# A change to a kernel

A Trainium2 kernel in Tile. Each change is traced through the code before it is run; then its result is given, and at the end why.

## The inputs

From the reference program:

~~~python
D_MODEL = 1024
BATCH = 1
SEQ = 256
DEPTH = 2
GRID_W = 64
CTX_LEN = 256
HEAD_DIM = 64
ATTN_WIDTH = D_MODEL // 2
N_Q_HEADS = ATTN_WIDTH // HEAD_DIM
N_KV_HEADS = N_Q_HEADS // 4
GQA_GROUP = N_Q_HEADS // N_KV_HEADS
KV_WIDTH = N_KV_HEADS * HEAD_DIM
POOL_WINDOWS = (2, 4, 8, 16)
N_POOL_GROUPS = len(POOL_WINDOWS)
POOL_WIDTH = D_MODEL // 4
POOL_GROUP = POOL_WIDTH // N_POOL_GROUPS
N_FOURIER_GROUPS = 4
FOURIER_WIDTH = D_MODEL // 4
FOURIER_GROUP = FOURIER_WIDTH // N_FOURIER_GROUPS
MIX_WIDTH = ATTN_WIDTH + POOL_WIDTH + FOURIER_WIDTH
Q_END = ATTN_WIDTH
K_END = Q_END + KV_WIDTH
KV_END = K_END + KV_WIDTH
POOL_END = KV_END + POOL_WIDTH
IN_WIDTH = POOL_END + FOURIER_WIDTH
D_FF = -(-8 * D_MODEL // (3 * 256)) * 256
Q_BLOCK = 128
ROPE_THETA = 10000.0
EPS = 1e-6
CONV_WIDTH = 512
CONV_K = 31
N_HEADS = 8
QK_DIM = 64
V_DIM = 2 * QK_DIM
ATTN_WIDTH_2 = N_HEADS * V_DIM
QK_COLS = N_HEADS * 2 * QK_DIM
D_FF_2 = 4 * D_MODEL
ROPE_BASE = 10000.0
CONV_OFF = 0
def setup_inputs(seed=0):
    out = dict(first_inputs(seed))
    for name, value in second_inputs(seed + 1).items():
        if name != "x":
            out[name + "_2"] = value
    return out
def setup_inputs(seed=0):
    import zlib
    import numpy as np
    out = dict(_drawn_inputs(seed))
    spreads = {}
    factors = {'b_ada': 2.813,
     'g_mix': 5.12,
     'g_ffn': 3.017,
     'q_gain': 8.0,
     'k_gain': 8.0,
     'pool_scale': 7.207,
     'norm1_g_2': 8.0,
     'b_gate_2': 64.0,
     'q_norm_g_2': 28.929,
     'k_norm_g_2': 25.067,
     'lam_q_2': 3.752,
     'lam_k_2': 3.771,
     'attn_norm_g_2': 64.0,
     'b_dw_2': 64.0,
     'conv_ln_g_2': 64.0,
     'conv_ln_b_2': 64.0,
     'norm2_g_2': 6.733}
    for name, (base, spread) in spreads.items():
        noise = np.random.default_rng([zlib.crc32(name.encode()), seed]).standard_normal(out[name].shape)
        drawn = base * np.exp(spread * noise) if base else spread * noise
        out[name] = __import__('jax').numpy.asarray(drawn.astype(out[name].dtype))
    for name, factor in factors.items():
        out[name] = (out[name] * factor).astype(out[name].dtype)
    return out
~~~

## The kernel

This version passes the check below. Parts that the changes do not touch are left out, as marked.

~~~python
import math
from contextlib import ExitStack
import numpy as np
import concourse.bass as bass
import concourse.tile as tile
from concourse import mybir
from concourse.masks import make_identity
from concourse._compat import with_exitstack
F32 = mybir.dt.float32
F32R = mybir.dt.float32r
AF = mybir.ActivationFunctionType
ALU = mybir.AluOpType
AX = mybir.AxisListType
PSUM = bass.MemoryType.PSUM
P = 128
D = 1024
# ... lines 17 to 37 stand in the diff
            "ti": (pool("ti", 8), 16),
            "th": (pool("th", 8), 16),
            "ta": (pool("ta", 24), 16),
        }
        self.psum = {n: pool("ps" + n, b, space=PSUM) for n, b in
                     (("mm", 3), ("S", 2), ("T", 1), ("po", 1), ("ms", 1))}
# ... lines 44 to 49 stand in the diff
    def sb(self, tag, w=None, dt=F32):
        pool, n = self.pools[tag]
        t = pool.tile([P, n], dt, tag=tag, name=self.nm(tag))
        return t if w is None else t[:, :w]
    def act(self, w=None, dt=F32):
        return self.sb("act", w, dt)
    def ps(self, tag):
        return self.psum[tag].tile([P, 512], F32, tag=tag, name=self.nm("p" + tag))
    def const(self, shape, s, dt=F32):
        return self.cp.tile(shape, dt, tag=s, name=s)
    def layer(self, shape, s, **k):
# ... lines 61 to 81 stand in the diff
                hi.append(h[:, i * 256 : (i + 1) * 256])
                lo.append(l[:, i * 256 : (i + 1) * 256])
# ... lines 84 to 90 stand in the diff
        n = len(hi)
# ... lines 92 to 107 stand in the diff
        nc = self.nc
        hi, lo = self.wunits(src)
        xh, xl = xs
        n = len(hi)
        for pr in pairs:
            bank = self.ps("mm")
            for jj in range(2):
                o = bank[:, jj * 256 : jj * 256 + 256]
                t = slice((2 * pr + jj) * P, (2 * pr + jj + 1) * P)
                for k in range(n):
                    nc.tensor.matmul(o, lhsT=xh[k][:, t], rhs=hi[k], start=(k == 0), stop=False)
                    nc.tensor.matmul(o, lhsT=xh[k][:, t], rhs=lo[k], start=False, stop=False)
                    nc.tensor.matmul(o, lhsT=xl[k][:, t], rhs=hi[k], start=False, stop=(k == n - 1))
            evac(pr, bank)
    def split(self, hi, lo, src):
        self.nc.scalar.copy(hi, src)
        self.nc.vector.tensor_tensor(lo, src, hi.bitcast(F32), op=ALU.subtract)
    def split_act(self, src, dst, ch, nT):
        x, l = self.act(dt=F32R), self.act(dt=F32R)
        self.split(x, l, src)
        for b in range(len(ch)):
            dst[0].append(x[:, b * nT : (b + 1) * nT])
            dst[1].append(l[:, b * nT : (b + 1) * nT])
    def rpow(self, ss, w, inv, tag):
        m = self.sb(tag, w)
        self.nc.vector.tensor_scalar(m, ss, inv, EPS, op0=ALU.mult, op1=ALU.add)
        r = self.sb(tag, w)
        self.nc.gpsimd.tensor_tensor(r, m, self.mhalf[:, :w], op=ALU.pow)
        return r
    def setup(self):
        nc = self.nc
        self.ident = self.const([P, P], "ident")
        make_identity(nc, self.ident)
# ... lines 141 to 146 left out
        self.xT = [self.const([P, 512], f"xT{k}") for k in range(KC)]
        self.cv = {}
    def cond(self, sfx):
        nc, a = self.nc, self.a
        stg = self.sb("tmp")
        nc.gpsimd.dma_start(stg[0:8, 0:P], a["c" + sfx].rearrange("b (k p) -> (b k) p", p=P))
        nc.gpsimd.dma_start(stg[8:16, 0:P], a["c_ctx" + sfx].rearrange("(k p) -> k p", p=P))
        ps = self.ps("ms")
        nc.tensor.transpose(ps[:, :16], stg[:16, :P], self.ident[:16, :16])
# ... lines 156 to 158 left out
        nc.scalar.activation(t, c, AF.Tanh, scale=0.5)
        u = self.sb("ti")
        nc.vector.scalar_tensor_tensor(u, t, 1.0, c, op0=ALU.add, op1=ALU.mult)
        cv = self.layer([P, KC, 32], "cv", bufs=1)
        nc.gpsimd.memset(cv, 0.0)
        nc.vector.tensor_scalar(cv[:, :, 0:2], u.rearrange("p (s k) -> p k s", s=2), 0.5, None, op0=ALU.mult)
        self.cv[sfx] = cv
    def columns(self, name, parts):
        nc = self.nc
        stg = self.sb("tmp")
        n = 0
        for ap in parts:
            nc.gpsimd.dma_start(stg[n : n + ap.shape[0], 0:P], ap)
            n += ap.shape[0]
        ps = self.ps("ms")
        nc.tensor.transpose(ps[:, :n], stg[:n, :P], self.ident[:n, :n])
# ... lines 175 to 178 left out
        return ap.rearrange("(n p) -> n p", p=P)
    def ada_begin(self, sfx, i, bcol, g1, g2, h1, h2):
        A = self.layer([P, 48, 2], "ada")
        w = self.a["w_ada" + sfx][i]
        for u in (0, 4, 1, 5, 2, 6, 3, 7) + tuple(range(8, 24)):
            v = u // 4
            post = {1: ("sc", g1), 4: ("sc", g2), 2: ("ga", h1), 5: ("ga", h2)}.get(v)
            self.queue.append((A, u, w, sfx, bcol, post))
        return A
    def ada_step(self):
# ... lines 189 to 202 stand in the diff
        for t in range(2):
            nc.tensor.transpose(ps[:, 256 + t * P : 256 + (t + 1) * P], s[:, t * P : (t + 1) * P], self.ident)
        r = self.sb("ti", 4).rearrange("p (t s) -> p t s", s=2)
        nc.vector.tensor_reduce(r, ps[:, 256:].rearrange("p (t j q) -> p t q j", t=2, j=4)[:, :, 0:2, :],
                                axis=AX.X, op=ALU.add)
        o = A[:, 2 * u : 2 * u + 2, :]
        nc.vector.tensor_tensor(o, r, bcol[:, 2 * u : 2 * u + 2].unsqueeze(2).to_broadcast([P, 2, 2]), op=ALU.add)
        if post is None:
            return
        kind, v = post
        if kind == "sc":
            c = (2 * u) % 8
            nc.vector.scalar_tensor_tensor(o, o, 1.0, v[:, c : c + 2].unsqueeze(2).to_broadcast([P, 2, 2]),
                                           op0=ALU.add, op1=ALU.mult)
        elif v != 1.0:
            nc.vector.tensor_scalar(o, o, v, None, op0=ALU.mult)
    def tick(self, n=1):
        while n and self.queue:
            self.ada_step()
            n -= 1
    def need(self, A, units):
        while self.queue and any(q[0] is A and q[1] < units for q in self.queue):
# ... lines 225 to 238 stand in the diff
    def rstd_bcast(self, sq, nt, inv):
        nc = self.nc
        ss = self.ps("S")
        for j in range(nt):
            nc.tensor.matmul(ss[:, j : j + 1], lhsT=sq[:, j * P : (j + 1) * P], rhs=self.ones[:, 0:1],
                             start=True, stop=True)
        r = self.rpow(ss[:, :nt], nt, inv, "ti")
        R = self.ps("T")[:, : nt * P]
        for j in range(nt):
            nc.tensor.matmul(R[:, j * P : (j + 1) * P], lhsT=r[:, j : j + 1].to_broadcast([P, P]), rhs=self.ident,
                             start=True, stop=True)
        return R
    def sumsq(self, tiles, n):
        nc = self.nc
        acc = None
        for k, t in enumerate(tiles):
            sq = self.sb("tmp", n)
            nc.scalar.activation(sq, t[:, :n], AF.Square)
            if acc is None:
                acc = sq
            else:
                nc.vector.tensor_tensor(acc, acc, sq, op=ALU.add)
        return acc
    def norm(self, n, A, scb, shb):
        nc = self.nc
        R = self.rstd_bcast(self.sumsq(self.xT, n), n // P, 1.0 / D)
        hh, hl = [], []
        per = 512 // n
        for k in range(KC):
            if k % per == 0:
                h, l = self.act(dt=F32R), self.act(dt=F32R)
            t = self.sb("tmp", n)
            nc.vector.tensor_tensor(t, self.xT[k][:, :n], R, op=ALU.mult)
            for s in range(n // T):
                c = slice(s * T, (s + 1) * T)
                nc.scalar.activation(t[:, c], t[:, c], AF.Identity, bias=A[:, shb + k, s : s + 1],
                                     scale=A[:, scb + k, s : s + 1])
            o = slice((k % per) * n, (k % per + 1) * n)
            self.split(h[:, o], l[:, o], t)
            hh.append(h[:, o])
            hl.append(l[:, o])
        return hh, hl
    def residual(self, k0, ch, ps, A, gb, nT):
        for b, m in enumerate(ch):
            k = k0 + m
            for s in range(nT // T):
                c = slice(s * T, (s + 1) * T)
                self.nc.vector.scalar_tensor_tensor(self.xT[k][:, c], ps[:, b * nT + s * T : b * nT + (s + 1) * T],
                                                    A[:, gb + k, s : s + 1], self.xT[k][:, c],
                                                    op0=ALU.mult, op1=ALU.add)
# ... lines 289 to 302 left out
    def heads(self, ps, n, pr, tab, dup=1):
        nc = self.nc
        G, cs, sn, inner = tab
        w = 2 * n * 64
        out = self.sb("zo")
        z = self.sb("hd", w)
        t3 = lambda x: x.rearrange("p (t c) -> p t c", t=2)
        h3 = lambda x: x.rearrange("p (h d) -> p h d", d=64)
        h4 = lambda x: x.rearrange("p (t h d) -> p t h d", t=2, d=64)
        nc.scalar.copy(t3(z), ps)
        sq = self.sb("hd", w)
        nc.scalar.activation(sq, z, AF.Square)
        ss = self.sb("th", 2 * n)
        nc.vector.tensor_reduce(ss, h3(sq), axis=AX.X, op=ALU.add)
        r = self.rpow(ss, 2 * n, 1.0 / 64, "th")
        y = self.sb("hd", w)
        if pr == 0:
            nc.gpsimd.tensor_tensor(h4(y), h4(z), cs.unsqueeze(2).to_broadcast([P, 2, n, 64]), op=ALU.mult)
            for s in range(2):
                for o in range(32 // inner):
                    a = o * 2 * inner + s * inner
                    b = o * 2 * inner + (1 - s) * inner
                    nc.vector.tensor_tensor(h4(sq)[:, :, :, a : a + inner], h4(z)[:, :, :, b : b + inner],
                                            sn[:, :, a : a + inner].unsqueeze(2).to_broadcast([P, 2, n, inner]),
                                            op=ALU.mult)
            nc.vector.tensor_tensor(y, y, sq, op=ALU.add)
        else:
            nc.gpsimd.tensor_tensor(h3(y), h3(z), G.unsqueeze(1).to_broadcast([P, 2 * n, 64]), op=ALU.mult)
        if dup == 1:
            nc.vector.tensor_tensor(h3(out), h3(y), r.unsqueeze(2).to_broadcast([P, 2 * n, 64]), op=ALU.mult)
        else:
            nc.vector.tensor_tensor(out.rearrange("p (h u d) -> p h u d", u=dup, d=64),
                                    h3(y).unsqueeze(2).to_broadcast([P, 2 * n, dup, 64]),
                                    r.unsqueeze(2).unsqueeze(3).to_broadcast([P, 2 * n, dup, 64]), op=ALU.mult)
        return out
    def to_feat(self, zs, c):
        ps = self.ps("ms")
        n = len(zs) * T
        for j in range(2 * len(zs)):
            self.nc.tensor.transpose(ps[:, j * P : (j + 1) * P], zs[j // 2][:, (j % 2) * 256 + c * P :][:, :P], self.ident)
        t = self.act()
        self.nc.scalar.copy(t[:, :n], ps[:, :n])
        return t
    def softmax_raw(self, qT, kT, half, q0, k0):
        nc = self.nc
        nk = 512 - k0
        d = slice(half * 64, half * 64 + 64)
        S = self.ps("S")[:, :nk]
        nc.tensor.matmul(S, lhsT=qT[d, q0 : q0 + P], rhs=kT[d, k0:512], start=True, stop=True)
        mx = self.sb("ta", 1)
        nc.vector.tensor_reduce(mx, S, axis=AX.X, op=ALU.max)
        nm = self.sb("ta", 1)
        nc.vector.tensor_scalar(nm, mx, -0.125, None, op0=ALU.mult)
        p = self.sb("ap", nk)
        rs = self.sb("ta", 1)
        nc.scalar.activation(p, S, AF.Exp, bias=nm, scale=0.125, accum_out=rs)
        ri = self.sb("ta", 1)
        nc.vector.reciprocal(ri, rs)
        return p, ri
    def transpose_p(self, p):
        nk = p.shape[1]
        ps = self.ps("T")
# ... lines 365 to 370 stand in the diff
    def block1_params(self, i):
        a = self.a
        pc = self.columns("p1", [self.rows(a["b_ada"][i]), self.rows(a["g_mix"][i]), self.rows(a["g_ffn"][i]),
                                 self.rows(a["pool_scale"][i])])
        return pc, self.ada_begin("", i, pc, pc[:, 48:56], pc[:, 56:64], 1.0, 0.5)
    def block1(self, i, pc, A):
        nc, a = self.nc, self.a
        upd = i == 0
        nT = 512 if upd else T
        streams = [0, 1] if upd else [0]
        self.need(A, 8)
        tabq = self.rope_tables(self.rope1, a["q_gain"][i], 16)
        tabk = self.rope_tables(self.rope1, a["k_gain"][i], 16)
        h = self.norm(512, A, 8, 0)
        w = a["w_in"][i]
        V = self.act()
        zk = []
        def ev_kv(pr, ps):
            p3 = ps.rearrange("p (t c) -> p t c", t=2)
            nc.scalar.copy(V[:, pr * 256 : pr * 256 + 256].rearrange("p (t c) -> p t c", t=2), p3[:, :, 128:256])
# ... lines 391 to 419 stand in the diff
        wg, wd = a["w_gate_up"][i], a["w_down"][i]
        F = wg.shape[1] // 2
        f0 = 0
        for nb in (8, 8, 6):
            fa = ([], [])
            for pr in range(nb // 2):
                col = (f0 + 2 * pr) * P
                us = []
                def ev_g(ch, ps):
                    t = self.sb("tmp")
                    nc.scalar.activation(t, ps, AF.Tanh, scale=0.5)
                    nc.vector.scalar_tensor_tensor(t, t, 1.0, ps, op0=ALU.add, op1=ALU.mult)
                    us.append(t)
                def ev_u(ch, ps):
                    t = us.pop(0)
                    nc.vector.tensor_tensor(t, t, ps, op=ALU.mult)
                    self.split_act(t, fa, ch, nT)
                self.proj(wg[:, col : col + 256], f, nT, ev_g)
                self.proj(wg[:, F + col : F + col + 256], f, nT, ev_u)
            for c in range(4):
                self.proj(wd[f0 * P : (f0 + nb) * P, c * 256 : c * 256 + 256], fa, nT,
                          lambda ch, ps, c=c: self.residual(c * 2, ch, ps, A, 40, nT))
            f0 += nb
    def attend1(self, c, qT, kT, V, streams, m):
# ... lines 444 to 470 stand in the diff
        for g in range(2):
            self.nc.gpsimd.dma_start(wb[g * 64 : g * 64 + 64, g * 64 : g * 64 + 64], src[g])
        return wb
    def pool_mix(self, i, up, streams, m, scol):
        nc, a = self.nc, self.a
        n = len(streams) * T
        band = [self.act() for _ in range(4)]
        for t in range(2):
            for b in range(2):
                nc.gpsimd.dma_start(band[t * 2 + b], a["band"][t * P : (t + 1) * P, b * 512 : (b + 1) * 512])
        for c in range(2):
            ps = self.ps("ms")
            for s in streams:
                for t in range(2):
                    for g in range(2):
                        nc.tensor.matmul(ps[g * 64 : g * 64 + 64, s * T : (s + 1) * T],
                                         lhsT=up[s][:, t * 256 + c * P + g * 64 :][:, :64],
                                         rhs=band[t * 2 + c][:, g * T : (g + 1) * T], start=(t == 0), stop=(t == 1))
            d = self.sb("tmp", n)
# ... lines 490 to 493 left out
            nc.scalar.activation(d, py, AF.Copy, scale=scol[:, c : c + 1])
            x, l = self.act(n, F32R), self.act(n, F32R)
            self.split(x, l, d)
            m[0][4 + c], m[1][4 + c] = x, l
    def fourier_mix(self, i, uf, streams, m):
        nc, a = self.nc, self.a
        n = len(streams) * T
        dft = [self.act() for _ in range(2)]
        for t in range(2):
            nc.gpsimd.dma_start(dft[t], a["dft"][t * P : (t + 1) * P, :])
        dc = self.sb("po")
# ... lines 505 to 510 left out
            M = self.sb("po")
            nc.vector.tensor_copy(M, pm[:, :256])
            py = self.ps("po")[:, :n]
# ... lines 514 to 517 left out
                q = self.sb("tmp")
# ... lines 519 to 532 left out
    def block2(self, i, pc, wd, A):
        nc, a = self.nc, self.a
        upd = i == 0
        nT = 512 if upd else T
        ns = nT // T
# ... lines 538 to 543 left out
        bg, lng, lnb, ang = hb[:, 0:16], hb[:, 16:20], hb[:, 20:24], hb[:, 24:25]
        bdw = pc[:, 80:84]
        nc.vector.tensor_scalar(wd[:, :124], wd[:, :124], 0.5, None, op0=ALU.mult)
        tabq = self.rope_tables(self.rope2, a["q_norm_g_2"][i], 32)
        tabk = self.rope_tables(self.rope2, a["k_norm_g_2"][i], 32)
        lq, lk = self.sb("po", P), self.sb("po", P)
        nc.gpsimd.dma_start(lq, a["lam_q_2"][i].rearrange("c d -> (c d)").partition_broadcast(P))
        nc.gpsimd.dma_start(lk, a["lam_k_2"][i].rearrange("c d -> (c d)").partition_broadcast(P))
        nc.vector.tensor_tensor(lq, lq, lk, op=ALU.mult)
        l2 = self.sb("ti", 2)
        nc.vector.tensor_reduce(l2, lq.rearrange("p (c d) -> p c d", d=64), axis=AX.X, op=ALU.add)
        le = self.sb("ti", 2)
        nc.scalar.activation(le, l2, AF.Exp)
        lam = self.layer([P, 1], "lam")
        nc.vector.tensor_tensor(lam, le[:, 0:1], le[:, 1:2], op=ALU.subtract)
        nc.vector.tensor_scalar(lam, lam, lam_init, None, op0=ALU.add)
        h = self.norm(512, A, 8, 0)
        w = a["w_in_2"][i]
        zp, zc = [], [None] * 4
        def glu(cp):
            ts = []
            def ev_g(ch, ps):
                t = self.act()
                nc.scalar.activation(t, ps, AF.Tanh, scale=0.5)
                ts.append(t)
            def ev_a(ch, ps):
                z = ts.pop(0)
                nc.vector.scalar_tensor_tensor(z, z, 1.0, ps, op0=ALU.add, op1=ALU.mult)
                for b in range(len(ch)):
                    zp.append(z[:, b * nT : (b + 1) * nT])
            self.proj(w[:, 512 + cp * 256 : 512 + cp * 256 + 256], h, nT, ev_g)
            self.proj(w[:, cp * 256 : cp * 256 + 256], h, nT, ev_a)
        def tap(c, t):
            if zc[c] is None:
                zc[c] = self.act(nT)
            av = zc[c].rearrange("p (s q) -> p s q", q=T)
            zv = zp[c].rearrange("p (s q) -> p s q", q=T)
            wt = wd[:, t * 4 + c : t * 4 + c + 1]
            d = t - 15
            if d == 0:
                nc.vector.tensor_scalar(av, zv, wt, bdw[:, c : c + 1], op0=ALU.mult, op1=ALU.add)
                return
            lo, hi = max(0, -d), min(T, T - d)
            nc.vector.scalar_tensor_tensor(av[:, :, lo:hi], zv[:, :, lo + d : hi + d], wt, av[:, :, lo:hi],
                                           op0=ALU.mult, op1=ALU.add)
        glu(0)
        glu(1)
        for c in range(4):
# ... lines 592 to 618 stand in the diff
        for c in range(4):
            nc.tensor.matmul(M, lhsT=self.lnw, rhs=zc[c], start=(c == 0), stop=(c == 3))
        for c in range(4):
            nc.vector.tensor_tensor(zc[c], zc[c], M, op=ALU.subtract)
        R = self.rstd_bcast(self.sumsq(zc, n), n // P, 1.0 / 512)
        cm = ([], [])
        for c in range(4):
            y = zc[c]
            nc.vector.tensor_tensor(y, y, R, op=ALU.mult)
            nc.scalar.activation(y, y, AF.Identity, bias=lnb[:, c : c + 1], scale=lng[:, c : c + 1])
            t = self.sb("tmp", n)
            nc.scalar.activation(t, y, AF.Tanh)
            nc.vector.scalar_tensor_tensor(y, t, 1.0, y, op0=ALU.add, op1=ALU.mult)
            x, l = self.act(n, F32R), self.act(n, F32R)
# ... lines 633 to 661 stand in the diff
            self.split(x, l, f)
            ax[0].append(x)
            ax[1].append(l)
        m = ([], [])
        def ev_m(ch, ps):
            t, u = ga.pop(0), uc.pop(0)
            gated(t, ps)
            nc.vector.tensor_tensor(t, t, u, op=ALU.add)
            self.split_act(t, m, ch, nT)
        for cp in range(4):
            self.proj(a["w_attn_out_2"][i][:, cp * 256 : cp * 256 + 256], ax, nT, ev_m)
        self.need(A, 12)
        for c in range(4):
            self.proj(a["w_out_2"][i][:, c * 256 : c * 256 + 256], m, nT,
                      lambda ch, ps, c=c: self.residual(c * 2, ch, ps, A, 16, nT))
        self.need(A, 20)
        f = self.norm(nT, A, 32, 24)
        self.need(A, 24)
        w1, w2 = a["w_mlp1_2"][i], a["w_mlp2_2"][i]
        for b in range(4):
            fa = ([], [])
            def ev(ch, ps):
                t = self.sb("tmp")
                nc.scalar.activation(t, ps, AF.Relu)
                nc.gpsimd.tensor_tensor(t, t, t, op=ALU.mult)
                self.split_act(t, fa, ch, nT)
            for pr in range(4):
                self.proj(w1[:, b * 1024 + pr * 256 : b * 1024 + pr * 256 + 256], f, nT, ev)
            for c in range(4):
                self.proj(w2[b * 1024 : (b + 1) * 1024, c * 256 : c * 256 + 256], fa, nT,
# ... lines 692 to 733 stand in the diff
        self.cond("")
        p10 = self.block1_params(0)
        self.load_tokens(a["x"][0], 0)
        self.load_tokens(a["ctx"][0], T)
        ropes = []
        for n in ("rope_1", "rope_2"):
            c = self.const([P, 2, 2, 64], n)
            nc.gpsimd.dma_start(c, a[n].rearrange("r (t p) d -> p r t d", p=P))
            ropes.append((c[:, 0], c[:, 1]))
# ... lines 743 to 750 left out
        if STOP >= 3:
            self.load_tokens(a["ctx_2"][0], T)
# ... lines 753 to 756 left out
        for t in range(2):
            for kh in range(2):
                ps = self.ps("S")
                for k in range(4):
                    nc.tensor.transpose(ps[:, k * P : (k + 1) * P], self.xT[kh * 4 + k][:, t * P : (t + 1) * P], self.ident)
                o = self.sb("tmp")
                nc.scalar.copy(o, ps)
                nc.sync.dma_start(self.out[0, t * P : (t + 1) * P, kh * 512 : (kh + 1) * 512], o)
@with_exitstack
def two_block_kernel(ctx: ExitStack, tc: tile.TileContext, a: dict, out: bass.AP):
    Net(ctx, tc, a, out).run()
def shape_constants():
    L, HD, GW = 256, 64, 64
    t = np.arange(L)
    row, col = (t // GW).astype(np.float32), (t % GW).astype(np.float32)
    fr = np.power(np.float32(10000.0), -np.arange(16, dtype=np.float32) / np.float32(16))
    ar, ac = row[:, None] * fr, col[:, None] * fr
# ... lines 774 to 777 left out
    for g, w in enumerate((2, 4, 8, 16)):
        lo, hi = np.clip(t - w // 2, 0, L), np.clip(t + w - w // 2, 0, L)
# ... lines 780 to 782 left out
    ang = 2 * np.pi * (np.outer(t, t) % L) / L
    dft = np.concatenate([np.cos(ang), np.sin(ang)], 1)
    c = np.arange(HD)
    ang = 2 * np.pi * (np.outer(c, c) % HD) / HD
# ... lines 787 to 809 left out
~~~

## The check

Each version is built for the chip and then run in the instruction-level simulator with its race detector on. The run must end, and the outputs must be finite and agree with the reference within bounds. A version can fail by a data race, a semaphore race, a deadlock, NaN or inf, wrong values, a read of memory that it has not written, or a refusal by the build. The simulator fills memory that was never written with NaN and refuses most reads of bytes that still belong to an earlier tile. Tile gives a tile its slot at its first write; tiles of one tag take their slots in the order in which the code first writes them, while other ready work may be reordered; a deadlock over slots is found when the kernel is built. The race detector takes semaphore waits and drains, with what follows from them, as order. Queue order serves between TensorE's matmuls and transposes, except in the row-tile case below; on another engine it does not order a compute instruction's write after an earlier compute instruction's read, whatever the distance. It also counts as data races, when nothing orders them, two engines on one PSUM bank and 32-partition quadrant, reads included; two matmuls from different row tiles of one tiling mode into one bank and quadrant; and two Pool instructions in which different Q7 cores both read or both write the same 16 partitions, the cores being counted from each operand's start partition. A wait on an engine's compute instruction covers its earlier compute instructions. Most reads of SBUF or PSUM bytes last written under another tensor's name are refused, padding included.

## Change 1, to the kernel above

~~~diff
--- before.py
+++ after.py
@@ -17,21 +17,22 @@
 KC = 8
 T = 256
 EPS = 1e-6
-NACT = 43
+NACT = 42
 STOP = 4
+LAG = 2
 class Net:
     def __init__(self, ctx, tc, a, out):
         self.tc, self.nc, self.a, self.out = tc, tc.nc, a, out
         pool = lambda name, bufs, **k: ctx.enter_context(tc.tile_pool(name=name, bufs=bufs, **k))
         self.cp = pool("cp", 1)
-        self.raw = pool("raw", 2)
+        self.raw = pool("raw", 3)
         self.whp = pool("whp", 4)
         self.wlp = pool("wlp", 4)
         self.lay = pool("lay", 2)
         self.pools = {
             "act": (pool("act", NACT), 512),
-            "tmp": (pool("tmp", 6), 512),
-            "ap": (pool("ap", 7), 512),
+            "tmp": (pool("tmp", 5), 512),
+            "ap": (pool("ap", 11), 512),
             "hd": (pool("hd", 4), 512),
             "zo": (pool("zo", 3), 512),
             "po": (pool("po", 4), 256),
@@ -44,6 +45,8 @@
         self.n = 0
         self.queue = []
         self.bg = []
+        self.units = []
+        self.late = []
     def nm(self, s):
         self.n += 1
         return f"{s}_{self.n}"
@@ -61,21 +64,24 @@
         return self.lay.tile(shape, F32, tag=s, name=self.nm(s), **k)
     def soon(self):
         return self.tc.high_priority(100000)
+    def load(self, src):
+        m = src.shape[0] // P
+        raw = self.raw.tile([P, 1024], F32, tag="raw", name=self.nm("raw"))
+        self.nc.sync.dma_start(raw[:, : m * 256].rearrange("p (k n) -> p k n", n=256),
+                               src.rearrange("(k p) n -> p k n", p=P))
+        return raw
     def wunits(self, src):
         nc = self.nc
         kk = src.shape[0] // P
-        with self.soon():
-            raw = self.raw.tile([P, 2048], F32, tag="raw", name=self.nm("raw"))
-            rv = raw[:, : kk * 256].rearrange("p (k n) -> p k n", n=256)
-            nc.sync.dma_start(rv, src.rearrange("(k p) n -> p k n", p=P))
         hi, lo = [], []
         k = 0
         while k < kk:
             m = min(4, kk - k)
             with self.soon():
+                raw = self.load(src[k * P : (k + m) * P, :])
                 h = self.whp.tile([P, 1024], F32R, tag="wh", name=self.nm("wh"))
                 l = self.wlp.tile([P, 1024], F32R, tag="wl", name=self.nm("wl"))
-                r = raw[:, k * 256 : (k + m) * 256]
+                r = raw[:, : m * 256]
                 nc.scalar.copy(h[:, : m * 256], r)
                 nc.vector.tensor_tensor(l[:, : m * 256], r, h[:, : m * 256].bitcast(F32), op=ALU.subtract)
             for i in range(m):
@@ -84,7 +90,7 @@
             k += m
         self.tick()
         return hi, lo
-    def proj(self, src, xs, nT, evac):
+    def proj(self, src, xs, nT, evac, runs=None):
         nc = self.nc
         hi, lo = self.wunits(src)
         xh, xl = xs
@@ -92,16 +98,20 @@
         per = 512 // nT
         banks = [self.ps("mm") for _ in range(2 // per)]
         outs = [banks[i // per][:, (i % per) * nT : (i % per + 1) * nT] for i in range(2)]
-        step = 4 if per == 1 else n
-        for k0 in range(0, n, step):
+        if runs is None:
+            runs = [range(0, min(4, n)), range(4, n)]
+        order = [k for r in runs for k in r]
+        if per == 2:
+            runs = [order]
+        for run in runs:
             for i in range(2):
                 o = outs[i]
                 w = slice(i * P, (i + 1) * P)
-                for k in range(k0, min(n, k0 + step)):
+                for k in run:
                     a, b = xh[k][:, :nT], xl[k][:, :nT]
-                    nc.tensor.matmul(o, lhsT=hi[k][:, w], rhs=a, start=(k == 0), stop=False)
+                    nc.tensor.matmul(o, lhsT=hi[k][:, w], rhs=a, start=(k == order[0]), stop=False)
                     nc.tensor.matmul(o, lhsT=hi[k][:, w], rhs=b, start=False, stop=False)
-                    nc.tensor.matmul(o, lhsT=lo[k][:, w], rhs=a, start=False, stop=(k == n - 1))
+                    nc.tensor.matmul(o, lhsT=lo[k][:, w], rhs=a, start=False, stop=(k == order[-1]))
         for b, bank in enumerate(banks):
             evac(list(range(b * per, b * per + per)), bank)
     def projt(self, src, xs, pairs, evac):
@@ -189,14 +199,13 @@
         nc = self.nc
         A, u, w, sfx, bcol, post = self.queue.pop(0)
         with self.soon():
-            raw = self.raw.tile([P, 2048], F32, tag="raw", name=self.nm("raw"))
-            rv = raw.rearrange("p (k n) -> p k n", n=256)
-            nc.sync.dma_start(rv, w[:, u * 256 : (u + 1) * 256].rearrange("(k p) n -> p k n", p=P))
+            rv = [self.load(w[b * 512 : (b + 1) * 512, u * 256 : (u + 1) * 256]).rearrange("p (k n) -> p k n", n=256)
+                  for b in range(2)]
         ps = self.ps("ms")
         for i in range(2):
             for j in range(4):
                 k = 2 * j + i
-                nc.tensor.matmul(ps[32 * j : 32 * j + 32, :256], lhsT=self.cv[sfx][:, k, :], rhs=rv[:, k, :],
+                nc.tensor.matmul(ps[32 * j : 32 * j + 32, :256], lhsT=self.cv[sfx][:, k, :], rhs=rv[k // 4][:, k % 4, :],
                                  start=(i == 0), stop=(i == 1))
         s = self.sb("po")
         nc.vector.tensor_copy(s, ps[:, :256])
@@ -225,14 +234,16 @@
             self.ada_step()
     def load_tokens(self, src, c0):
         nc = self.nc
-        raw = self.raw.tile([P, 2048], F32, tag="raw", name=self.nm("xr"))
-        nc.sync.dma_start(raw.rearrange("p (t d) -> p t d", t=2), src.rearrange("(t p) d -> p t d", p=P))
+        raw = []
+        for t in range(2):
+            raw.append(self.raw.tile([P, 1024], F32, tag="raw", name=self.nm("xr")))
+            nc.sync.dma_start(raw[t], src[t * P : (t + 1) * P, :])
         for k in range(0, KC, 2):
             ps = self.ps("S")
             for kk in range(2):
                 for t in range(2):
                     o = (kk * 2 + t) * P
-                    nc.tensor.transpose(ps[:, o : o + P], raw[:, t * D + (k + kk) * P :][:, :P], self.ident)
+                    nc.tensor.transpose(ps[:, o : o + P], raw[t][:, (k + kk) * P :][:, :P], self.ident)
             for kk in range(2):
                 eng = nc.vector.tensor_copy if k % 4 else nc.scalar.copy
                 eng(self.xT[k + kk][:, c0 : c0 + T], ps[:, kk * 256 : (kk + 1) * 256])
@@ -365,6 +376,34 @@
         for c in range(nk // P):
             self.nc.tensor.transpose(ps[:, c * P : (c + 1) * P], p[:, c * P : (c + 1) * P], self.ident)
         return ps[:, :nk].rearrange("p (c q) -> p c q", q=P)
+    def pump(self, n):
+        for _ in range(n):
+            if not self.units:
+                break
+            a, b, c = self.units.pop(0)
+            a()
+            self.late.append((b, c))
+            self.stage()
+        if not self.units and n >= 100:
+            while any(x is not None for x in self.late):
+                self.stage(True)
+            self.late = []
+    def stage(self, drain=False):
+        L = self.late
+        nb = [i for i, x in enumerate(L) if x is not None and x[0] is not None]
+        if nb and (drain or len(nb) > LAG):
+            i = nb[0]
+            L[i][0]()
+            L[i] = (None, L[i][1])
+        nb = [i for i, x in enumerate(L) if x is not None and x[0] is not None]
+        nc_ = [i for i, x in enumerate(L) if x is not None and x[0] is None]
+        if nc_ and (len(nc_) > 1 or not nb):
+            i = nc_[0]
+            if L[i][1] is not None:
+                L[i][1]()
+            L[i] = None
+        while L and L[0] is None:
+            L.pop(0)
     def background(self, n):
         for _ in range(min(n, len(self.bg))):
             self.bg.pop(0)()
@@ -391,29 +430,33 @@
             zk.append(self.heads(p3[:, :, 0:128], 2, pr, tabk, dup=2))
         self.projt(w[:, 512:768], h, [0, 1], ev_kv)
         kT = [self.to_feat(zk, g) for g in range(2)]
+        m = ([None] * KC, [None] * KC)
         qT = []
         for gq in range(2):
             zq = []
             self.projt(w[:, gq * 256 : gq * 256 + 256], h, streams,
                        lambda pr, ps: zq.append(self.heads(ps.rearrange("p (t c) -> p t c", t=2), 4, pr, tabq)))
             qT += [self.to_feat(zq, cc) for cc in range(2)]
-        m = ([None] * KC, [None] * KC)
+            for c in range(2 * gq, 2 * gq + 2):
+                self.attend1(c, qT[c], kT[gq], V, streams, m)
+            self.pump(6)
         up, uf = [], []
         def side(col, dst):
             dst += [self.act() for _ in streams]
             self.projt(w[:, col : col + 256], h, streams, lambda pr, ps: nc.scalar.copy(dst[pr], ps))
-        self.attend1(0, qT[0], kT[0], V, streams, m)
         side(768, up)
-        self.attend1(1, qT[1], kT[0], V, streams, m)
+        self.pump(6)
         side(1024, uf)
-        self.attend1(2, qT[2], kT[1], V, streams, m)
+        self.pump(4)
         self.pool_mix(i, up, streams, m, pc[:, 64:66])
-        self.attend1(3, qT[3], kT[1], V, streams, m)
+        self.pump(4)
         self.fourier_mix(i, uf, streams, m)
+        self.pump(100)
         self.need(A, 12)
         for c in range(4):
             self.proj(a["w_out"][i][:, c * 256 : c * 256 + 256], m, nT,
-                      lambda ch, ps, c=c: self.residual(c * 2, ch, ps, A, 16, nT))
+                      lambda ch, ps, c=c: self.residual(c * 2, ch, ps, A, 16, nT),
+                      runs=[(0, 1, 2), (4, 5, 6, 7), (3,)])
         self.need(A, 20)
         f = self.norm(nT, A, 32, 24)
         self.need(A, 24)
@@ -444,27 +487,37 @@
         nc = self.nc
         g = c // 2
         x, l = self.act(dt=F32R), self.act(dt=F32R)
-        for s in streams:
+        m[0][c], m[1][c] = x, l
+        def group(s):
             k0 = s * T
             nkc = (512 - k0) // P
-            po = self.ps("po")[:, :T]
-            for half in range(2):
-                PT = [self.sb("ap") for _ in range(nkc // 2)]
-                for j in range(2):
-                    p, ri = self.softmax_raw(qT, kT, half, s * T + j * P, k0)
-                    nc.gpsimd.tensor_scalar(p, p, ri, None, op0=ALU.mult)
-                    tp = self.transpose_p(p)
-                    for b in range(nkc // 2):
-                        nc.scalar.copy(PT[b].rearrange("p (c q) -> p c q", q=T)[:, :, j * P : (j + 1) * P],
-                                       tp[:, 2 * b : 2 * b + 2, :])
+            st = {}
+            def pv():
+                po = self.ps("po")[:, :T]
                 for kc in range(nkc):
                     t = k0 // P + kc
-                    nc.tensor.matmul(po[half * 64 : half * 64 + 64, :],
-                                     lhsT=V[:, t * P + g * 64 : t * P + g * 64 + 64],
-                                     rhs=PT[kc // 2][:, (kc % 2) * T : (kc % 2 + 1) * T],
-                                     start=(kc == 0), stop=(kc == nkc - 1))
-            self.split(x[:, s * T : (s + 1) * T], l[:, s * T : (s + 1) * T], po)
-        m[0][c], m[1][c] = x, l
+                    for half in range(2):
+                        nc.tensor.matmul(po[half * 64 : half * 64 + 64, :],
+                                         lhsT=V[:, t * P + g * 64 : t * P + g * 64 + 64],
+                                         rhs=st["pt", half][kc // 2][:, (kc % 2) * T : (kc % 2 + 1) * T],
+                                         start=(kc == 0), stop=(kc == nkc - 1))
+                self.split(x[:, s * T : (s + 1) * T], l[:, s * T : (s + 1) * T], po)
+            for j in range(2):
+                for half in range(2):
+                    def A(j=j, half=half):
+                        p, ri = self.softmax_raw(qT, kT, half, s * T + j * P, k0)
+                        nc.vector.tensor_scalar(p, p, ri, None, op0=ALU.mult)
+                        st[j, half] = p
+                    def B(j=j, half=half):
+                        if j == 0:
+                            st["pt", half] = [self.sb("ap") for _ in range(nkc // 2)]
+                        tp = self.transpose_p(st[j, half])
+                        for b in range(nkc // 2):
+                            nc.scalar.copy(st["pt", half][b].rearrange("p (c q) -> p c q", q=T)[:, :, j * P : (j + 1) * P],
+                                           tp[:, 2 * b : 2 * b + 2, :])
+                    self.units.append((A, B, pv if j and half else None))
+        for s in streams:
+            group(s)
     def blockdiag(self, src):
         wb = self.sb("po", P)
         self.nc.gpsimd.memset(wb, 0.0)
@@ -592,27 +645,51 @@
             for t in [15] + [t for t in range(31) if t != 15]:
                 self.bg.append(lambda c=c, t=t: tap(c, t))
         am = []
-        def qkv(hp):
+        def gate(base, cp):
+            ts = []
+            def ev(ch, ps):
+                t = self.act()
+                for b, m in enumerate(ch):
+                    c = base + cp * 2 + m
+                    o = slice(b * nT, (b + 1) * nT)
+                    nc.scalar.activation(t[:, o], ps[:, o], AF.Tanh, scale=0.5, bias=bg[:, c : c + 1])
+                ts.append(t)
+            col = 4096 + (base // 8) * 1024 + cp * 256
+            self.proj(w[:, col : col + 256], h, nT, ev)
+            return ts
+        def gated(t, ps):
+            nc.vector.scalar_tensor_tensor(t, t, 1.0, ps, op0=ALU.add, op1=ALU.mult)
+        p3 = lambda ps: ps.rearrange("p (t c) -> p t c", t=2)
+        ga = []
+        def heads_group(hp):
             zk, zq = [], []
-            p3 = lambda ps: ps.rearrange("p (t c) -> p t c", t=2)
             c = hp * 256
-            self.projt(w[:, 2048 + c : 2304 + c], h, [0, 1], lambda pr, ps: zk.append(self.heads(p3(ps), 4, pr, tabk)))
-            kT = [self.to_feat(zk, hh) for hh in range(2)]
+            st = {}
+            def k_():
+                self.projt(w[:, 2048 + c : 2304 + c], h, [0, 1], lambda pr, ps: zk.append(self.heads(p3(ps), 4, pr, tabk)))
+                st["k"] = [self.to_feat(zk, hh) for hh in range(2)]
+            def q_():
+                self.projt(w[:, 1024 + c : 1280 + c], h, range(ns),
+                           lambda pr, ps: zq.append(self.heads(p3(ps), 4, pr, tabq)))
+                st["q"] = [self.to_feat(zq, hh) for hh in range(2)]
+            def v_():
+                V = [self.act() for _ in range(2)]
+                self.projt(w[:, 3072 + c : 3328 + c], h, [0, 1], lambda pr, ps: nc.scalar.copy(V[pr], ps))
+                for hh in range(2):
+                    self.attend2(hh, st["q"][hh], st["k"][hh], V, ns, am, lam, ang)
+            return [k_, q_, v_]
+        for f in heads_group(0):
+            f()
             self.background(4)
-            self.projt(w[:, 1024 + c : 1280 + c], h, range(ns), lambda pr, ps: zq.append(self.heads(p3(ps), 4, pr, tabq)))
-            qT = [self.to_feat(zq, hh) for hh in range(2)]
-            self.background(4)
-            V = [self.act() for _ in range(2)]
-            self.projt(w[:, 3072 + c : 3328 + c], h, [0, 1], lambda pr, ps: nc.scalar.copy(V[pr], ps))
-            self.background(4)
-            return qT, kT, V
-        cur = qkv(0)
         for hp in range(4):
-            qT, kT, V = cur
-            for hh in range(2):
-                if hh == 0 and hp < 3:
-                    cur = qkv(hp + 1)
-                self.attend2(hh, qT[hh], kT[hh], V, ns, am, lam, ang)
+            fill = heads_group(hp + 1) if hp < 3 else [lambda c=c: ga.extend(gate(8, c)) for c in range(4)]
+            n = 4 * ns
+            for q, f in enumerate(fill):
+                self.pump(n * (q + 1) // (len(fill) + 1) - n * q // (len(fill) + 1))
+                f()
+                self.background(4)
+            self.pump(n - n * len(fill) // (len(fill) + 1))
+        self.pump(100)
         self.background(len(self.bg))
         n = nT
         M = self.ps("T")[:, :n]
@@ -633,29 +710,13 @@
             self.split(x, l, y)
             cm[0].append(x)
             cm[1].append(l)
-        def gate(base, cp):
-            ts = []
-            def ev(ch, ps):
-                t = self.act()
-                for b, m in enumerate(ch):
-                    c = base + cp * 2 + m
-                    o = slice(b * nT, (b + 1) * nT)
-                    nc.scalar.activation(t[:, o], ps[:, o], AF.Tanh, scale=0.5, bias=bg[:, c : c + 1])
-                ts.append(t)
-            col = 4096 + (base // 8) * 1024 + cp * 256
-            self.proj(w[:, col : col + 256], h, nT, ev)
-            return ts
-        def gated(t, ps):
-            nc.vector.scalar_tensor_tensor(t, t, 1.0, ps, op0=ALU.add, op1=ALU.mult)
-        uc, ga = [], []
+        uc = []
         for cp in range(4):
             ts = gate(0, cp)
             uc += ts
             ts = list(ts)
             self.proj(a["w_conv_out_2"][i][:, cp * 256 : cp * 256 + 256], cm, nT,
                       lambda ch, ps: gated(ts.pop(0), ps))
-        for cp in range(4):
-            ga += gate(8, cp)
         ax = ([], [])
         for f in am:
             x, l = self.act(nT, F32R), self.act(nT, F32R)
@@ -692,42 +753,57 @@
                           lambda ch, ps, c=c: self.residual(c * 2, ch, ps, A, 40, nT))
     def attend2(self, hh, qT, kT, V, ns, am, lam, ang):
         nc = self.nc
-        af = self.act(ns * T)
-        for s in range(ns):
+        st = {}
+        def group(s):
             k0 = s * T
             nkc = (512 - k0) // P
-            po = self.ps("po")
+            nk = nkc * P
+            lo = {}
+            def post():
+                o = self.sb("po")
+                nc.scalar.copy(o, lo["po"][:, :256])
+                sq = self.sb("po")
+                ss = self.sb("ta", 2)
+                nc.scalar.activation(sq, o, AF.Square)
+                nc.vector.tensor_reduce(ss, sq.rearrange("p (j d) -> p j d", d=P), axis=AX.X, op=ALU.add)
+                r = self.rpow(ss, 2, 1.0 / P, "ta")
+                nc.vector.tensor_tensor(o.rearrange("p (j d) -> p j d", d=P), o.rearrange("p (j d) -> p j d", d=P),
+                                        r.unsqueeze(2).to_broadcast([P, 2, P]), op=ALU.mult)
+                pt = self.ps("T")
+                for j in range(2):
+                    nc.tensor.transpose(pt[:, j * P : (j + 1) * P], o[:, j * P : (j + 1) * P], self.ident)
+                nc.scalar.activation(st["af"][:, s * T : (s + 1) * T], pt[:, :256], AF.Copy, scale=ang)
             for j in range(2):
-                q0 = s * T + j * P
-                p1, r1 = self.softmax_raw(qT, kT, 0, q0, k0)
-                p2, r2 = self.softmax_raw(qT, kT, 1, q0, k0)
-                lr = self.sb("ta", 1)
-                nc.vector.tensor_tensor(lr, r2, lam, op=ALU.mult)
-                nc.gpsimd.tensor_scalar(p2, p2, lr, None, op0=ALU.mult)
-                nc.vector.scalar_tensor_tensor(p1, p1, r1, p2, op0=ALU.mult, op1=ALU.subtract)
-                tp = self.transpose_p(p1)
-                W = self.sb("ap", nkc * P)
-                nc.scalar.copy(W.rearrange("p (c q) -> p c q", q=P), tp)
-                for kc in range(nkc):
-                    t = k0 // P + kc
-                    nc.tensor.matmul(po[:, j * P : (j + 1) * P], lhsT=W[:, kc * P : (kc + 1) * P],
-                                     rhs=V[t // 2][:, (t % 2) * 256 + hh * P :][:, :P],
-                                     start=(kc == 0), stop=(kc == nkc - 1))
-                self.background(3)
-            o = self.sb("po")
-            nc.scalar.copy(o, po[:, :256])
-            sq = self.sb("po")
-            ss = self.sb("ta", 2)
-            nc.scalar.activation(sq, o, AF.Square)
-            nc.vector.tensor_reduce(ss, sq.rearrange("p (j d) -> p j d", d=P), axis=AX.X, op=ALU.add)
-            r = self.rpow(ss, 2, 1.0 / P, "ta")
-            nc.vector.tensor_tensor(o.rearrange("p (j d) -> p j d", d=P), o.rearrange("p (j d) -> p j d", d=P),
-                                    r.unsqueeze(2).to_broadcast([P, 2, P]), op=ALU.mult)
-            pt = self.ps("T")
-            for j in range(2):
-                nc.tensor.transpose(pt[:, j * P : (j + 1) * P], o[:, j * P : (j + 1) * P], self.ident)
-            nc.scalar.activation(af[:, s * T : (s + 1) * T], pt[:, :256], AF.Copy, scale=ang)
-        am.append(af)
+                def A(j=j):
+                    if s == 0 and j == 0:
+                        st["af"] = self.act(ns * T)
+                        am.append(st["af"])
+                    q0 = s * T + j * P
+                    p1, r1 = self.softmax_raw(qT, kT, 0, q0, k0)
+                    p2, r2 = self.softmax_raw(qT, kT, 1, q0, k0)
+                    lr = self.sb("ta", 1)
+                    nc.vector.tensor_tensor(lr, r2, lam, op=ALU.mult)
+                    nc.vector.tensor_scalar(p2, p2, lr, None, op0=ALU.mult)
+                    nc.vector.scalar_tensor_tensor(p1, p1, r1, p2, op0=ALU.mult, op1=ALU.subtract)
+                    lo[j] = p1
+                def B(j=j):
+                    tp = self.transpose_p(lo[j])
+                    lo["W", j] = self.sb("ap", nk)
+                    nc.scalar.copy(lo["W", j].rearrange("p (c q) -> p c q", q=P), tp)
+                def C(j=j):
+                    if j == 0:
+                        lo["po"] = self.ps("po")
+                    for kc in range(nkc):
+                        t = k0 // P + kc
+                        nc.tensor.matmul(lo["po"][:, j * P : (j + 1) * P], lhsT=lo["W", j][:, kc * P : (kc + 1) * P],
+                                         rhs=V[t // 2][:, (t % 2) * 256 + hh * P :][:, :P],
+                                         start=(kc == 0), stop=(kc == nkc - 1))
+                    if j == 1:
+                        post()
+                    self.background(3)
+                self.units.append((A, B, C))
+        for s in range(ns):
+            group(s)
     def run(self):
         nc, a = self.nc, self.a
         self.setup()
~~~

### Trace

1. The diff in its order.
   - Pools: `NACT` goes from 43 to 42, `raw` from 2 slots of 2048 columns to 3 slots of 1024, `tmp` from 6 to 5, `ap` from 7 to 11. `LAG`, `units` and `late` are new.
   - `load` and `wunits`: one raw tile per four k-chunks.
   - `proj`: a `runs` order with start/stop flags on `order[0]` and `order[-1]`, in the `mm` banks.
   - `ada_step` and `load_tokens`: two raw tiles each.
   - `pump` and `stage`: a software pipeline of A, B, C closures.
   - `block1`: attention is queued as units, and `w_out` gets `runs`.
   - `attend1`: tags `ap`, `ta`, PSUM `S`, `T`, `po`. The normalisation moves from Pool to Vector.
   - `block2`: `gate`, `gated` and `ga` move up. `heads_group` replaces `qkv`, and the `gate(8, c)` calls become fill work under the last heads.
   - `attend2`: units over `ap`, `po`, `T` and `act`.

2. SBUF space, in bytes per partition: `act` -2048, `tmp` -2048, `ap` +4·2048 = +8192, `raw` 3·4096 - 2·8192 = -4096. The sum is 0, so the total equals that of the version that fitted. PSUM stays at 3+2+1+1+1 = 8 banks.

3. Raw slots. Can three be too few? `ada_step` holds two until its matmuls. `load_tokens` holds two. `wunits` writes one, and its only readers are the copy and the subtract. The most that must coexist is two. `rv[k // 4][:, k % 4, :]` for k=7 reads tile 1, chunk 3, which is rows 896 to 1023, the rows that chunk 7 had before. Closed.

4. `proj`. With n=8 and nT=512 the default runs are 0..3 and 4..7. With n=4 the second range is empty and `order[-1]` is 3. With n=6 it is 4..5. With `runs=[(0,1,2),(4,5,6,7),(3,)]`, start falls on k=0 and stop on k=3, each output having its own bank. With nT=256 both outputs share a bank, and `runs = [order]` finishes output 0 before output 1 starts. The Trainium skill's PSUM page says a `first_mm` clears the written-bits of the whole bank over its quadrants, not the data, so a finished group keeps its sums. Closed.

5. `stage`. After the A of unit u, B of u-2 runs once three Bs are pending, and C of u-3 once two entries await C. Trips: u=1 and 2 only append. u=3 runs B1. u=4 runs B2 and C1. u=5 runs B3 and C2. At `pump(100)` the drain loop runs one B, while any is pending, and then a C per trip until every entry is None. Finished entries form a prefix, so `L.pop(0)` removes exactly those.

6. `ap` slots, `attend1` with s=0 (two PT tiles per half). After A3 there are p1..p3. B1 adds 2, making 5, then p1 goes. A4 gives 5, and B2 adds 2, making 7. With stream 0 only (i=1), A7 gives p5, p6, p7 plus 4 PT = 7. B5 adds 2, making 9, and then C4 frees four. Nine is below 11. `attend2` holds about three p1, one p2 and two or three W, which also fits.

7. PSUM `po`. `attend1.pv` takes it and releases it inside one closure. kc is now outer and half inner, so two groups are open in one bank. The outputs are partitions 0..63 and 64..127, which are different quadrants. The PSUM page states that groups in different quadrants of one bank are independent. In `attend2` the bank lives from C0 to C1. Between them run only S, T, `mm` and `ms` users, and C closures run in order. Column groups j=0 and j=1 are sequential. No fault.

8. `act` slots in `block2`, i=0, nT=512. `norm(512, ...)` has per=1, so every k takes an h and an l: 16 tiles, read until the last `gate`. The GLU leaves 4 `zp`, and the taps trade each for a `zc`, so 4 or 5 are live. A head pair holds 2 kT, 2 qT and 2 V. `am` grows by 2 per pair.
   - hp=3 pumps 1, 2, 1, 2, 2 units, since n=8 and the divisor is 5.
   - After the first: 16 + at most 5 + `am` 7 + old V 2 + new 6 = 36, and the gate makes 38.
   - Before the last gate 6 units are done: 16 + 5 + 8 + (q1, k1, V) 4 + `ga` 6 = 39 at most, and the gate makes 41.
   
   This phase fits in 42.

9. After the heads, does it still fit? After `self.pump(100)` and the remaining taps: h 16, `zc` 4, `am` 8, `ga` 8 = 36. The `ga` count: `gate(8, c)` for c=0..3, each `proj` with nT=512 calls `ev` for two banks, and each call takes `t = self.act()`, so 8 tiles. Their first reader is `ga.pop(0)` in `ev_m`, during `w_attn_out_2`. The `am` tiles are first read by `for f in am`, after the `uc` loop.

10. The `cm` loop takes `x, l = self.act(n, F32R), self.act(n, F32R)` for four c and frees `zc[c]` after each split: 38→37, 39→38, 40→39, 41→40. Its end state is 16 + 8 `cm` + 8 `am` + 8 `ga` = 40.

11. The `uc` loop. `gate(0, 0)` writes two new `act` tiles, making 42, exactly full. They are kept by `uc += ts`. The convolution product `gated(ts.pop(0), ps)` works in place and frees nothing. `gate(0, 1)` needs a 43rd tile at its first tanh write. Could something be released by other work first?
    - h needs the matmuls of `gate(0, 2)` and `gate(0, 3)`.
    - `cm` needs the `w_conv_out_2` projections up to cp=3.
    - `am` needs the splits, whose own x and l are later `act` tiles.
    - `ga` and `uc` need `ev_m`, after those splits.
    
    The h and `cm` matmuls cannot run ahead either. `gate(0, 1)` holds two `mm` banks until its tanh evacuates them, and that tanh lacks its `act` slot. Only one `mm` bank remains, while each later projection wants two in tag order. The wait closes on itself.

12. Did the order before the change have the same peak? There `ga` was filled after the `uc` loop: 16 + 8 + 8 + 8 `uc` = 40, then `cm` left before `ga` came. The new order asks for 16 + 8 + 8 + 8 + 8 = 48, so even 43 slots would fall short. The count agrees with the passing constant.

13. Engines of the moved work: `nc.vector.tensor_scalar(p, p, ri, ...)` takes an SBUF tensor and a [P,1] scalar, which is legal. `st["pt", half]` is filled by both j closures before `pv`, because C of the last unit follows its B. In `block1`, `m[0][c]` is set early, but `pump(100)` runs the last splits before `w_out`. No value fault appears.

14. Weighing: space, flags, pipeline order and bank sharing close. The `act` demand in `block2` at i=0 exceeds 42 at the second `gate(0, cp)`, and every release lies behind that allocation on any schedule. The forecast is a slot deadlock, found while the kernel is built, before any values are computed.

Verdict before the run: it deadlocks (chance of passing: 3 in 100).

### Result

The version deadlocked.

~~~text
DeadlockException: Deadlock detected!
Tile act_3021_14135 (needed by I-14136, InstActivation from kernel.py::655) is waiting for a slot of tag 'act' of pool 'act' (bufs=42); all of that tag's slots are held by act_1910_9635, act_1911_9636, act_1913_9643, act_1914_9644, act_1916_9651, act_1917_9652, act_1919_9659, act_1920_9660, act_1922_9667, act_1923_9668, act_1925_9675, act_1926_9676, act_1928_9683, act_1929_9684, act_1931_9691, act_1932_9692, act_2068_10539, act_2188_11026, act_2279_11351, act_2416_11896, act_2507_12220, act_2645_12764, act_2735_13087, act_2770_13224, act_2771_13226, act_2822_13405, act_2823_13407, act_2853_135 [cut]
Tile pmm_3032_14166 (needed by I-14179, InstMatmult from kernel.py::112) is waiting for a slot of tag 'mm' of pool 'psmm' (bufs=3); all of that tag's slots are held by pmm_3019_14085, pmm_3020_14086, pmm_3031_14165.
Tile raw_3079_14425 (needed by I-14426, InstDMACopy from kernel.py::70) is waiting for a slot of tag 'raw' of pool 'raw' (bufs=3); all of that tag's slots are held by raw_3048_14293, raw_3051_14299, raw_3058_14359.
Tile wh_3049_14295 (needed by I-14297, InstTensorCopy from kernel.py::85) is waiting for a slot of tag 'wh' of pool 'whp' (bufs=4); all of that tag's slots are held by wh_3024_14141, wh_3034_14195, wh_3037_14201, wh_3044_14261.
If the tiles on a line above must be live at the same time, raise bufs= for their tag or give some of them another tag.
  line 883, in kernel: build(nc, arrays)
  line 875, in build: with tile.TileContext(nc, schedule_with_timeline_sim=True) as tc:
~~~

## Trying a fix

Steps 11 and 12 found this fault. The line for `act_3021_14135` names the 43rd tile against `bufs=42`, at `InstActivation`, a gate's tanh; the holder list is cut. The `pmm_3032_14166`, `raw_3079_14425` and `wh_3049_14295` lines show work stalled behind it. The repair fills with `gate(0, c)` and makes `ga` last.

~~~diff
--- before.py
+++ after.py
@@ -661,5 +661,5 @@
             nc.vector.scalar_tensor_tensor(t, t, 1.0, ps, op0=ALU.add, op1=ALU.mult)
         p3 = lambda ps: ps.rearrange("p (t c) -> p t c", t=2)
-        ga = []
+        uc = []
         def heads_group(hp):
             zk, zq = [], []
@@ -683,5 +683,5 @@
             self.background(4)
         for hp in range(4):
-            fill = heads_group(hp + 1) if hp < 3 else [lambda c=c: ga.extend(gate(8, c)) for c in range(4)]
+            fill = heads_group(hp + 1) if hp < 3 else [lambda c=c: uc.extend(gate(0, c)) for c in range(4)]
             n = 4 * ns
             for q, f in enumerate(fill):
@@ -711,11 +711,11 @@
             cm[0].append(x)
             cm[1].append(l)
-        uc = []
+        ts = list(uc)
         for cp in range(4):
-            ts = gate(0, cp)
-            uc += ts
-            ts = list(ts)
             self.proj(a["w_conv_out_2"][i][:, cp * 256 : cp * 256 + 256], cm, nT,
                       lambda ch, ps: gated(ts.pop(0), ps))
+        ga = []
+        for cp in range(4):
+            ga += gate(8, cp)
         ax = ([], [])
         for f in am:
~~~

Four gates still fill under the last heads, now 8 `uc` tiles. The `cm` loop peaks at 41 and ends at 40. The convolution products allocate no `act` tile, `cm` then leaves 32, and `gate(8, cp)` raises that to 40. The splits of `am` start after h is released, and stay lower. The heads phase keeps its peak of 41 in 42 slots. The risk is a fault in later layers that the build had not reached. Chance of passing: 85 in 100.

The patched version passed the check.

The run confirms that the `act` demand now fits in 42 slots and that the later layers build and agree with the reference; the patched version was not run on a chip. It cures the fault by reordering the gate calls alone, and keeps four gate projections under the last heads. It gives up the early `gate(8, c)`, which now follows the convolution projections. The result does not confirm the forecast's separate counts of 41, 40 and 32.

## Why change 1 failed

The rule that decides the case is that a tile waits until a slot of its tag is released. The message states it; the counts come from the code. Before the change, `ga` was filled only after the `w_conv_out_2` projections, the last readers of `cm`, so the two sets of 8 tiles did not have to be live together. Early `uc` tiles keep that separation, because the convolution product is written into them in place.

On a chip. The build stops while the instructions are being ordered, so no program exists and nothing reaches a chip.

The trace in hindsight. Steps 9 to 12 decided it and hold: the counts after the heads, after the `cm` loop and after `gate(0, 0)`, the search for a release, and the comparison with the old order. The message confirms the tag and also step 11's remark on the `mm` banks, two held by the blocked evacuation and the third by a later projection that still wants its second bank. Which gate call stalled is inferred from the count. The patched version leaves the pipeline, `runs`, `po` and the pool sizes as they were, and its pass settles for the check the doubts closed in steps 2 to 7 and 13.

To carry over. When a change moves a producer of long-lived tiles earlier, recount every live tile of that tag at each later phase up to the first reader, not only in the phase it moves into. Then check whether each holder's release lies behind the allocation that would overflow.
